# A change to a kernel

A Trainium2 kernel in raw Bass. Each change is traced through the code before it is run; then its result is given, and at the end why.

## The inputs

From the reference program:

~~~python
D_MODEL = 1024
BATCH = 1
SEQ = 1024
DEPTH = 1
DEC_BATCH = 8
DEC_SEQ = 1
PAST_LEN = 512
PAGE_SIZE = 128
HEAD_DIM = 64
DIL_GROUPS = ((128, 1), (512, 4), (2048, 16))
HEADS_PER_GROUP = 4
N_ATTN_HEADS = HEADS_PER_GROUP * len(DIL_GROUPS)
ATTN_W = N_ATTN_HEADS * HEAD_DIM
ATTN_OUT_W = HEADS_PER_GROUP * HEAD_DIM
STRIDE_STEPS = 128
CHUNK = 128
SG_GROUPS = 4
SG_GROUP_W = 128
SG_W = SG_GROUPS * SG_GROUP_W
D_FF = -(-8 * D_MODEL // (3 * 256)) * 256
IN_W = 3 * ATTN_W + 2 * SG_W + 2 * D_MODEL
EPS = 1e-6
SCALE = HEAD_DIM ** -0.5
NEG = -1e30
kernel_name = 'gated_dilated_attn_gmlp_decoder_step'
_drawn_inputs = setup_inputs
def setup_inputs(seed: int = 0) -> dict:
    key = jax.random.key(seed)
    ks = jax.random.split(key, 24)
    f32 = jnp.float32
    def nrm(k, shape, scale):
        return jax.random.normal(k, shape, f32) * scale
    def gain(k, shape):
        return 1.0 + 0.05 * jax.random.normal(k, shape, f32)
    cache_len = [min(w, PAST_LEN) for (w, _) in DIL_GROUPS]
    return {
        'x_prompt': nrm(ks[0], (BATCH, SEQ, D_MODEL), 1.0),
        'x_sample': nrm(ks[1], (DEC_BATCH, DEC_SEQ, D_MODEL), 1.0),
        'cache_win0': nrm(ks[2], (DEPTH, DEC_BATCH, cache_len[0], 2, HEADS_PER_GROUP, HEAD_DIM), 1.0),
        'cache_win1': nrm(ks[3], (DEPTH, DEC_BATCH, cache_len[1], 2, HEADS_PER_GROUP, HEAD_DIM), 1.0),
        'cache_win2': nrm(ks[4], (DEPTH, DEC_BATCH, cache_len[2], 2, HEADS_PER_GROUP, HEAD_DIM), 1.0),
        'g_mix_pre': gain(ks[5], (DEPTH, D_MODEL)),
        'g_mix_post': gain(ks[6], (DEPTH, D_MODEL)),
        'g_ffn_pre': gain(ks[7], (DEPTH, D_MODEL)),
        'g_ffn_post': gain(ks[8], (DEPTH, D_MODEL)),
        'w_in': nrm(ks[9], (DEPTH, D_MODEL, IN_W), D_MODEL ** -0.5),
        'ln_v_g': gain(ks[10], (DEPTH, SG_W)),
        'ln_v_b': nrm(ks[11], (DEPTH, SG_W), 0.02),
        'w_sg': nrm(ks[12], (DEPTH, SG_GROUPS, CHUNK, CHUNK), 0.5 * CHUNK ** -0.5),
        'b_sg': 1.0 + nrm(ks[13], (DEPTH, SG_GROUPS, CHUNK), 0.1),
        'w_proj_attn': nrm(ks[14], (DEPTH, ATTN_OUT_W, D_MODEL), ATTN_OUT_W ** -0.5),
        'w_proj_sg': nrm(ks[15], (DEPTH, SG_W, D_MODEL), SG_W ** -0.5),
        'w_out': nrm(ks[16], (DEPTH, D_MODEL, D_MODEL), D_MODEL ** -0.5),
        'w_gate': nrm(ks[17], (DEPTH, D_MODEL, D_FF), D_MODEL ** -0.5),
        'w_up': nrm(ks[18], (DEPTH, D_MODEL, D_FF), D_MODEL ** -0.5),
        'w_down': nrm(ks[19], (DEPTH, D_FF, D_MODEL), D_FF ** -0.5),
    }
def setup_inputs(seed=0):
    import zlib
    import numpy as np
    out = dict(_drawn_inputs(seed))
    spreads = {}
    factors = {'ln_v_b': 2.759}
    for name, (base, spread) in spreads.items():
        noise = np.random.default_rng([zlib.crc32(name.encode()), seed]).standard_normal(out[name].shape)
        drawn = base * np.exp(spread * noise) if base else spread * noise
        out[name] = __import__('jax').numpy.asarray(drawn.astype(out[name].dtype))
    for name, factor in factors.items():
        out[name] = (out[name] * factor).astype(out[name].dtype)
    return out
~~~

## The kernel

This version passes the check below. Parts that the changes do not touch are left out, as marked.

~~~python
from contextlib import ExitStack
import concourse.bass as bass
from concourse import mybir
ALU = mybir.AluOpType
ACT = mybir.ActivationFunctionType
F32 = mybir.dt.float32
F32R = mybir.dt.float32r
BF16 = mybir.dt.bfloat16
I32 = mybir.dt.int32
P = 128
D = 1024
KD = D // P
SEQ = 1024
NS = 8
NT = SEQ + NS
# ... lines 16 to 22 left out
KF = FF // P
# ... lines 24 to 31 left out
STAGES = [("uv", 8, 8), ("qkv0", 9, 9), ("pb", 4, 8), ("gb0", 4, 4), ("qkv1", 9, 9), ("gb1", 4, 4),
          ("ga", 6, 6), ("pa", 2, 8), ("gc", 2, 2), ("wo", 24, 0), ("ffn", 62, 80), ("tail", 6, 12)]
U0, M0 = {}, {}
_u = _m = 0
for _name, _nu, _nm in STAGES:
    U0[_name], M0[_name] = _u, _m
# ... lines 38 to 40 left out
FG = 4
ROUNDS = KF // FG
RG = (0, 3 * P, 6 * P)
NG = (3 * P, 3 * P, NT - 6 * P)
# ... lines 45 to 51 left out
    j, tg, u = HEAD[s // 2]
# ... lines 53 to 74 left out
def build(nc, A, O):
    ctx = ExitStack()
    sem = lambda name: ctx.enter_context(nc.semaphore(name))
    base = (nc.sbuf_base + 31) // 32 * 32
    RB = KD * NT * 4
    R = [base + RB * i for i in range(5)]
# ... lines 81 to 85 left out
    def at(name, shape, dt, off):
        n = 4 if dt in (F32, F32R, I32) else 2
        for s in shape[1:]:
            n *= s
        assert off + n <= nc.sbuf_usable_end, (name, off, n)
        return nc.alloc_sbuf_tensor_at(name, shape, dt, offset=off), off + (n + 31) // 32 * 32
    with ctx:
# ... lines 93 to 100 left out
        f_hi = [at(f"f_hi{g}", [P, KD, NG[g]], F32R, R[1] + 4 * KD * RG[g])[0] for g in range(3)]
        mb, _ = at("mb", [P, KD, NT], F32, R[2])
        m_hi, _ = at("m_hi", [P, KD, NT], F32R, R[2])
        a_hi, _o = at("a_hi", [P, FG, NT], F32R, R[2])
        a_lo, _ = at("a_lo", [P, FG, NT], F32R, _o)
        d_hi = [at(f"d_hi{i}", [P, 8 * P], F32R, R[2] + 2 * NT * 4 + 4096 * i)[0] for i in range(2)]
        d_lo = [at(f"d_lo{i}", [P, 8 * P], F32R, R[2] + (FG + 2) * NT * 4 + 4096 * i)[0] for i in range(2)]
# ... lines 108 to 144 left out
        ga, _o = at("ga", [P, 6, NT], F32, R4)
# ... lines 146 to 150 left out
        f_lo = [at(f"f_lo{g}", [P, KD, NG[g]], F32R, R[3] + 4 * KD * RG[g])[0] for g in range(3)]
# ... lines 152 to 183 left out
        t1b, _ = at("t1b", [P, D], F32, last1 + 4 * KD * NG[2] - 4096)
# ... lines 185 to 187 left out
        zc, _ = at("zc", [P, KD, NG[2]], F32, R[1] + 4 * KD * RG[1])
        two = [nc.alloc_psum_tensor(name, [P, 1024], F32) for name in ("bank", "bankC", "psAB", "psT")]
        half = [[x[:, 512 * i:512 * i + 512] for i in range(2)] for x in two]
        bank, psT = [half[0][0], half[0][1], half[1][0]], half[3]
# ... lines 192 to 195 left out
        psY = [bank, [psA, psB, psC]]
        psZ = [psT, psR]
        psZ = [psZ[t % 2] for t in range(7)] + [bank[0:2], [bank[2], psC]]
        psZ2 = [two[3 - t % 2] for t in range(7)] + two[0:2]
        psW = {8: 2, 6: 1, 7: 3}
        gbank = bank[0:2]
        psS = [[psA, psB], [psC, bank[2]]]
# ... lines 203 to 205 left out
        full = [sem(f"bank_full{i}") for i in range(3)]
# ... lines 207 to 212 left out
        x_sq, x_v, x_sd, x_h, x_t, x_hi, x_lo = [sem("x_" + s) for s in (
            "squared", "var", "sd", "scaled", "turned", "hi", "lo")]
        uv_s = sem("uv_copied")
        tril_s, ws_t, ws_c = sem("w_sg_masked"), sem("w_sg_turned"), sem("w_sg_copied")
        ln_u, ln_v, ln_t, ln_var, ln_sd, ln_n, ln_mix, ln_o, ln_hi, ln_lo, ln_w, ln_wt = [sem("ln_" + s) for s in (
            "gelu_u", "gelu_v", "turned", "var", "sd", "normalised", "mixed", "gated", "hi", "lo", "weighted", "wturned")]
# ... lines 219 to 236 left out
        y_full, y_free = [[sem(f"y1_{name}{h}") for h in range(2)] for name in ("full", "free")]
# ... lines 238 to 241 left out
        ff_h, ff_l = sem("ff_hi"), sem("ff_lo")
# ... lines 243 to 246 left out
        tgc = [slice(TG * t, TG * t + TG) for t in range(3)]
        tgf = [slice(RG[g], RG[g] + NG[g]) for g in range(3)]
        tok = [slice(P * t, P * t + rows_of(t)) for t in range(9)]
# ... lines 250 to 258 left out
        def _(sp):
# ... lines 260 to 325 left out
            for i in range(6):
                load_ga(U0["ga"] + i, i)
# ... lines 328 to 340 left out
            for g in range(3):
                for n in range(8):
# ... lines 343 to 345 left out
                    if 2 <= n < 5 and t < 8:
                        if t == 0:
                            sp.wait_ge(full[2], M0["wo"])
# ... lines 349 to 364 left out
            for i in range(1, ROUNDS):
# ... lines 366 to 369 left out
            for j in range(2):
                load_pair(u + 2 * j, ROUNDS, j)
            for j in range(2):
                load_w(u + 4 + j, j, chunks(wd, 512 * ROUNDS, 2, 512 * j, 512), 2)
# ... lines 374 to 389 left out
        def _(pe):
            mm = nc.tensor.matmul
# ... lines 392 to 394 left out
            def product3(out, par, ws, hi, lo, k, tg, first, last):
                mm(out[:, 0:TG], w_hi[par][:, ws], hi[:, k, tgc[tg]], start=first, stop=False)
                mm(out[:, 0:TG], w_hi[par][:, ws], lo[:, k, tgc[tg]], start=False, stop=False)
                return mm(out[:, 0:TG], w_lo[par][:, ws], hi[:, k, tgc[tg]], start=False, stop=last)
            def job(m, par, b, tg, kc, width, hi, lo, out=None, wait=True, aside=None):
                if wait:
                    pe.wait_ge(free[tg], m + 1)
                for k in range(kc):
                    if aside and k in aside:
                        aside[k]()
                    ws = slice(width * k + P * b, width * k + P * b + P)
                    ins = product3(out or bank[tg], par, ws, hi, lo, k, tg, k == 0, k == kc - 1)
                return ins.then_inc(full[tg], 1)
            def unit(u, m, par, kc, hi, lo, before=None, after=None, aside=None):
                pe.wait_ge(w_lo_s, u + 1)
                mb_ = 8 // kc
                for b in range(mb_):
                    for tg in range(3):
                        if before and b == 0:
                            before(tg)
                        job(m + b, par, b, tg, kc, P * mb_, hi, lo, aside=aside(tg) if aside else None)
# ... lines 416 to 418 left out
            def first_job(n):
# ... lines 420 to 425 left out
                job(j, j, 0, tg, 8, P, h_hi, h_lo, bank[n % 3], wait=False)
# ... lines 427 to 476 left out
            def ln_mixing(c):
                if c == 0:
                    pe.wait_ge(ws_c, 1)
                if c < 8:
# ... lines 481 to 483 left out
                    for g in range(4):
                        ins = mm(psA[:, P * g:P * g + P], vt[:, P * g:P * g + P], wsT[:, g, :], start=True, stop=True)
# ... lines 486 to 504 left out
            def attention(pair, U, M):
                def scores(T):
# ... lines 507 to 510 left out
                    own = slice(P * T, P * T + P)
                    near = slice(max(P * T - P, 0), P * T + P)
                    n0 = near.stop - near.start
                    for e in range(2):
                        hd = slice(HD * e, HD * e + HD)
                        mm(psS[e][0][:, 256 - n0:256], qk[hd, 0, own], qk[hd, 3, near], start=True, stop=True)
                    for g in (1, 2):
                        for e in range(2):
                            hd = slice(HD * e, HD * e + HD)
                            ins = mm(psS[e][1][:, w * (g - 1):w * g], qk[hd, g, own], qk[hd, 3 + g, 256 * r:256 * r + w],
# ... lines 521 to 542 left out
                def pv(T):
# ... lines 544 to 549 left out
                    for kind, values in enumerate((near, far)):
                        for a, t in enumerate(values):
                            for e in range(2):
                                hd = slice(HD * e, HD * e + HD)
                                ins = mm(psT[kind][hd, 3 * P:4 * P], vtok[:, t, hd], prT[:, e, b, :],
# ... lines 555 to 558 left out
                def gates(c0):
                    for c in range(c0, c0 + 3):
# ... lines 561 to 566 left out
                        ins = product3(gbank[q % 2], (U + q // 3) % 2, slice(P * k, P * k + P), h_hi, h_lo, k, q % 3,
                                       k == 0, k == KD - 1)
                        if k == KD - 1:
                            ins.then_inc(full[q % 3], 1)
# ... lines 571 to 610 left out
            def merge_step(pair, j, tg):
                if (j, tg) == (0, 1):
                    merge_near(pair)
                elif (j, tg) == (1, 0):
                    merge_place(pair)
                elif (j, tg) == (1, 2):
# ... lines 617 to 624 left out
            def sample_step(j, tg):
# ... lines 626 to 635 left out
                elif (j, tg) == (3, 0):
# ... lines 637 to 639 left out
                    for g in range(GROUPS):
                        for p in range(2):
                            out = psB[0:NS, 32 * g:32 * g + 32].rearrange("k (n s) -> k n s", s=4)[:, :, 2 * p:2 * p + 2]
                            ins = mm(out, sqkv[:, p, 3 + g, :], qz[:, p, g], start=True, stop=True)
                    ins.then_inc(s_self, 1)
                elif (j, tg) == (3, 2):
# ... lines 646 to 661 left out
            def sample_pv():
                pe.wait_ge(s_ptc, 3)
                pe.wait_ge(sv_in, 16 * 24)
                for q, ps in ((0, psB), (1, psC)):
                    for g in range(GROUPS - 1):
                        for c in range(4):
                            mm(ps[32 * c:32 * c + 32, 0:256], spT[:, g, :], cv[:, 3 * (4 * q + c) + g, :],
                               start=(g == 0), stop=False)
                for q, ps in ((0, psB), (1, psC)):
                    for c in range(4):
                        mm(ps[32 * c:32 * c + 32, 0:256], spT[0:32, 2, :], cv[0:32, 3 * (4 * q + c) + 2, :],
                           start=False, stop=True)
                for g in range(GROUPS):
                    ins = mm(psA[0:32, 256:512], spT[0:NS, 3 + g, :], svt[:, g, 1, :], start=(g == 0), stop=(g == 2))
# ... lines 676 to 686 left out
            for j in range(6):
                u = U0["ga"] + j
# ... lines 689 to 691 left out
                unit(u, M0["ga"] + j, u % 2, 8, h_hi, h_lo, after=after,
# ... lines 693 to 695 left out
                unit(u, M0["pa"] + 4 * j, u % 2, 2, oa_hi, oa_lo, before=lambda tg: pe.wait_ge(oa_s, tg + 1))
            for j in range(2):
                u = U0["gc"] + j
                unit(u, M0["gc"] + j, u % 2, 8, h_hi, h_lo)
            F_TURNS = [(5, 0), (5, 1), (5, 2), (6, 0), (6, 1), (6, 2), (7, 0), (7, 1)]
            def f_turn(g, k):
                if k == 0:
                    pe.wait_ge(f_tok, 3 * g + 3)
                if 8 * g + k >= 2:
                    pe.wait_ge(f_l, 8 * g + k - 1)
                for i in range(3):
                    rows = rows_of(3 * g + i)
                    ins = turn(psT[k % 2][:, P * i:P * i + rows], tb[g][i][0:rows, P * k:P * k + P])
                ins.then_inc(f_t, 1)
            def wo_tile(g, h, q, i, par):
                t = 3 * g + i
                out = psY[h][i][0:rows_of(t), :]
                for b in range(2):
                    k, ws = 2 * q + b, slice(512 * b, 512 * b + 512)
                    mm(out, m_hi[:, k, tok[t]], w_hi[par][:, ws], start=(k == 0), stop=False)
                    mm(out, m_lo[:, k, tok[t]], w_hi[par][:, ws], start=False, stop=False)
                    ins = mm(out, m_hi[:, k, tok[t]], w_lo[par][:, ws], start=False, stop=(k == KD - 1))
                return ins
            for g in range(3):
                for n in range(8):
                    h, q = n // 4, n % 4
                    u = U0["wo"] + 8 * g + n
                    pe.wait_ge(w_lo_s, u + 1)
                    if g == 0 and h == 0:
                        pe.wait_ge(m_l, 6 * q + 6)
                    for i in range(3):
                        if q == 0 and g:
                            pe.wait_ge(y_free[h], 3 * g - 2 + i)
                        elif q == 0 and h == 0:
                            pe.wait_ge(free[i], M0["ffn"] + 1)
                        ins = wo_tile(g, h, q, i, u % 2)
                        if q == 3:
                            ins.then_inc(y_full[h], 1)
                        elif i == 2:
                            ins.then_inc(wo_unit, 1)
                        if g and (n, i) in F_TURNS:
                            f_turn(g - 1, F_TURNS.index((n, i)))
            def f_job(out, par, tg, aside={}):
                for k in range(KD):
                    if k in aside:
                        f_turn(2, aside[k])
                    ws = slice(P * k, P * k + P)
                    for w, x in ((w_hi, f_hi), (w_hi, f_lo), (w_lo, f_hi)):
                        ins = mm(out[:, 0:NG[tg]], w[par][:, ws], x[tg][:, k, :], start=(k == 0 and w is w_hi and x is f_hi),
                                 stop=(k == KD - 1 and w is w_lo))
                ins.then_inc(full[tg], 1)
            def d_job(out, hi, lo, tg, kc, at):
                for k in range(kc):
                    ws = at(k)
                    mm(out[:, 0:NG[tg]], hi[:, ws], a_hi[:, k, tgf[tg]], start=(k == 0), stop=False)
# ... lines 751 to 756 stand in the diff
            ASIDE = {5: {1: 0, 4: 1, 7: 2}, 6: {1: 3, 4: 4, 7: 5}, 7: {1: 6, 4: 7}}
            for s in range(2 * len(HEAD)):
                j, tg, u, n = head_at(s)
                pe.wait_ge(w_lo_s, u + 1)
                if n < 2:
                    pe.wait_ge(f_l, 8 * (tg + 1))
                if s < 3:
                    pe.wait_ge(y_free[0], 7 + s)
                else:
                    wait_head(s - 3)
                f_job(bank[s % 3], u % 2, tg, ASIDE.get(s, {}))
            def gate_up(i, js):
                for j in js:
                    for e in range(2):
                        pe.wait_ge(w_lo_s, UF + 12 * i + 2 * j + e + 1)
                        for tg in range(3):
                            if isinstance(i, int) and i == 0 and (j, e) == (2, 0):
                                wait_head(9 + tg)
                            pe.wait_ge(free[tg], M0["ffn"] + 16 * i + 2 * j + e + 1)
                            f_job(bank[tg], e, tg)
            def down(i):
                for j in range(4):
                    pe.wait_ge(w_lo_s, UF + 12 * i + 8 + j + 1)
                    for b in range(2):
                        for tg in range(3):
                            if j == 0 and b == 0:
                                pe.wait_ge(ff_l, 12 * i + 9 + tg + 1)
                            pe.wait_ge(free[tg], M0["ffn"] + 16 * i + 8 + 2 * j + b + 1)
                            d_job(bank[tg], w_hi[j % 2], w_lo[j % 2], tg, 4,
                                  lambda k, b=b: slice(256 * k + P * b, 256 * k + P * b + P))
            gate_up(0, (2, 3))
            down(0)
            for i in range(1, ROUNDS):
                gate_up(i, range(FG))
                down(i)
            gate_up(ROUNDS, (0,))
            def z_turn_tile(t):
                pe.wait_ge(free[t // 3], M0["tail"] + 13)
                if 2 <= t < 7:
                    pe.wait_ge(z_e, t - 1)
                rows = rows_of(t)
                for k in range(KD):
                    ins = turn(psZ[t][k // 4][0:rows, P * (k % 4):P * (k % 4) + P], y2[:, k, tok[t]])
                ins.then_inc(z_turn, 1)
            for n, (kind, tg, b) in enumerate(TAIL):
                m = M0["tail"] + TAIL_AT[kind] + b
                if (kind, tg, b) == ("d", 1, 0):
                    z_turn_tile(0)
                    z_turn_tile(1)
                elif (kind, tg, b) == ("g", 2, 0):
                    z_turn_tile(2)
                elif (kind, tg, b) == ("u", 2, 0):
                    z_turn_tile(3)
                elif (kind, tg, b) == ("d", 2, 0):
                    z_turn_tile(4)
                elif (kind, tg, b) == ("d", 2, 1):
                    z_turn_tile(5)
                if n < 3:
                    pe.wait_ge(free[n], M0["tail"] + 3)
                else:
                    k0, tg0, b0 = TAIL[n - 3]
# ... lines 818 to 827 stand in the diff
                    f_job(bank[n % 3], par, tg)
            def z_scaled_turn(t):
                rows, c = rows_of(t), (P * (t - 6) if t < 8 else 2 * P)
                if t == 8:
                    pe.wait_ge(z_e, 6)
                    pe.wait_ge(z_c, KD)
                else:
                    pe.wait_ge(z_sq, 7 if t == 6 else 8)
                for k in range(KD):
                    ins = turn(half[psW[t]][k // 4][0:rows, P * (k % 4):P * (k % 4) + P], zc[:, k, c:c + rows])
                ins.then_inc(z_ct, 1)
            z_turn_tile(8)
            z_turn_tile(6)
            z_scaled_turn(8)
            z_turn_tile(7)
            z_scaled_turn(6)
            z_scaled_turn(7)
        def by4(ps, n=P):
            return ps.rearrange("p (k n) -> p k n", k=4)[:, :, 0:n]
        @block.scalar
        def _(act):
            fn = nc.scalar.activation
            def split(u, par, m_used):
                act.wait_ge(w_in_s[par], 16 * (u // 2 + 1) if isinstance(u, int) else u)
                if m_used is not None:
                    act.wait_ge(full[2], m_used)
                fn(w_hi[par][:], w_raw[par][:], ACT.Copy).then_inc(w_hi_s, 1)
            def split_in(u0, per, i, j, m_used):
                u = u0 + j + 2
                par = u % 2
                if isinstance(i, int):
                    u += per * i
                    if u < UNITS:
                        split(u, par, m_used)
                    return
                act.wait_ge(w_in_s[par], 16 * (u // 2 + 1) + 8 * per * i)
                act.wait_ge(full[2], m_used)
                fn(w_hi[par][:], w_raw[par][:], ACT.Copy).then_inc(w_hi_s, 1)
            def square(t):
                src, rows = (xin[t], P) if t < 8 else (xins, NS)
                act.wait_ge(x_in[t], 16)
                if t >= 6:
                    act.wait_ge(x_sq, t - 5)
                fn(uv[0:rows, 2 + t % 6, 0:D], src[0:rows, :], ACT.Square, accum_out=stat[0:rows, t:t + 1]).then_inc(x_sq, 1)
            def x_high(t):
                n = P if t < 8 else NS
                act.wait_ge(x_t, t + 1)
                for a in range(2):
                    fn(h_hi[:, 4 * a:4 * a + 4, P * t:P * t + n], by4(psX[t % 2][a][:, :], n), ACT.Copy).then_inc(x_hi, 1)
            def first_copies(tg, js=(0, 1)):
                for j in js:
                    act.wait_ge(full[tg], j + 1)
                    fn(uv[:, j, tgc[tg]], bank[(2 * tg + j) % 3][:, 0:TG], ACT.Copy).then_inc(free[tg], 1)
            def rms(t):
                rows = P if t < 8 else NS
                act.wait_ge(x_v, t + 1)
# ... lines 884 to 926 left out
            with act.Fori(1, 4) as i:
                for j in range(2):
                    for tg in range(3):
                        act.wait_ge(full[tg], 2 * i + j + 1)
                        fn(uv[:, 2 * i + j, tgc[tg]], bank[tg][:, 0:TG], ACT.Copy).then_inc(free[tg], 1)
                    split_in(0, 2, i, j, 2 * i + j + 1)
            def qkv_copy(pair, j, tg):
                act.wait_ge(full[tg], M0[f"qkv{pair}"] + j + 1)
                src = bank[tg][:, 0:TG]
# ... lines 936 to 939 left out
                elif j < 6:
# ... lines 941 to 954 left out
            def gelus(c):
                n = P if c < 8 else NS
                cols = slice(P * c, P * c + n)
# ... lines 958 to 979 left out
            with act.Fori(0, 2) as i:
                for j in range(2):
                    for b in range(2):
                        for tg in range(3):
                            m = 4 * i + 2 * j + b
                            act.wait_ge(full[tg], M0["pb"] + m + 1)
                            fn(mb[:, m, tgc[tg]], bank[tg][:, 0:TG], ACT.Copy, scale=0.5).then_inc(free[tg], 1)
                    split_in(U0["pb"], 2, i, j, M0["pb"] + 4 * i + 2 * j + 2)
            def attention(pair, U, M):
                def probs(T, e):
# ... lines 990 to 992 left out
                    for kind, cols in enumerate((slice(256 - n0, 256), slice(256, 256 + 2 * w))):
# ... lines 994 to 1008 left out
                def gate(q):
                    m, G = M + q // 3, 12 * pair + q
                    act.wait_ge(full[q % 3], m + 1)
# ... lines 1012 to 1028 left out
                        probs(T + 1, 1)
                    if T % 2:
                        gate((12 * T + 11) // KD)
            def merge_copy(pair):
                act.wait_ge(mg_t, 2 * pair + 1)
                fn(srow[:, 0:512], psA[0:4, :], ACT.Copy).then_inc(mg_a, 1)
            def merge_exp(pair):
                act.wait_ge(mg_r, pair + 1)
                fn(wt[:, 1:3], wt[:, 1:3], ACT.Exp).then_inc(mg_e, 1)
            def merge_in(pair, j, tg):
                if (j, tg) == (0, 1):
                    merge_copy(pair)
                elif (j, tg) == (1, 1):
                    merge_exp(pair)
            attention(0, U0["gb0"], M0["gb0"])
            for j in range(9):
                if j == 6:
                    act.wait_ge(kv_d, 16 * 26)
                for tg in range(3):
                    qkv_copy(1, j, tg)
                    merge_in(0, j, tg)
                split_in(U0["qkv1"], 0, 0, j, M0["qkv1"] + j + 1)
            kv_copy(1)
            attention(1, U0["gb1"], M0["gb1"])
            def oa_high(tg):
                act.wait_ge(mg_done, 4)
                act.wait_ge(s_kq, 24)
                fn(oa_hi[:, :, tgc[tg]], oaT[:, :, tgc[tg]], ACT.Copy).then_inc(oa_h, 1)
            act.wait_ge(kv_d, 16 * 52)
            for j in range(6):
                for tg in range(3):
                    if (j, tg) == (4, 0):
                        act.wait_ge(s_kq, 24)
                    act.wait_ge(full[tg], M0["ga"] + j + 1)
                    fn(ga[:, j, tgc[tg]], bank[tg][:, 0:TG], ACT.Tanh, scale=0.5).then_inc(free[tg], 1)
                    if (j, tg) == (3, 2):
                        act.wait_ge(s_ssr, 1)
                        fn(ssr[:, 0:312], ssr[:, 0:312], ACT.Exp, scale=SCALE, bias=stat[0:32, 53:54],
                           accum_out=stat[0:32, 54:55]).then_inc(s_exp, 1)
                    merge_in(1, j, tg)
                    if (j, tg) == (5, 1):
                        act.wait_ge(s_oa, 8)
                        oa_high(2)
                split_in(U0["ga"], 0, 0, j, M0["ga"] + j + 1)
                if j == 4:
                    oa_high(0)
                    oa_high(1)
            def m_part(k):
                return (ga[:, k // 3] if k < 18 else p67[:, k // 3 - 6])[:, tgc[k % 3]]
            def m_high(k):
                act.wait_ge(m_t, k + 1)
                fn(m_hi[:, k // 3, tgc[k % 3]], m_part(k), ACT.Copy).then_inc(m_h, 1)
            def pa_copy(k):
                act.wait_ge(full[k % 3], M0["pa"] + k // 3 + 1)
                fn(m_part(k), bank[k % 3][:, 0:TG], ACT.Copy).then_inc(free[k % 3], 1)
            for k in range(5):
                m_high(k)
            split_in(U0["pa"], 0, 0, 0, M0["pa"] + 4)
            for k in range(5, 8):
                m_high(k)
            for k in range(18, 24):
                pa_copy(k)
                m_high(k - 10)
            split_in(U0["pa"], 0, 0, 1, M0["pa"] + 8)
            for k in range(14, 18):
                m_high(k)
            for k in range(18, 24):
                j, tg = k // 3 - 6, k % 3
                act.wait_ge(full[tg], M0["gc"] + j + 1)
                if k >= 20:
                    act.wait_ge(ga_s, k - 19)
                fn(gt[:, k % 2, :], bank[tg][:, 0:TG], ACT.Tanh, scale=0.5).then_inc(free[tg], 1)
                if tg == 2:
                    split_in(U0["gc"], 0, 0, j, M0["gc"] + j + 1)
                m_high(k)
            def split_out(w):
                g, h, q = (w - 2) // 8, (w - 2) % 8 // 4, (w - 2) % 4
                if q == 3:
                    act.wait_ge(y_full[h], 3 * g + 3)
                else:
                    act.wait_ge(wo_unit, 6 * g + 3 * h + q + 1)
                split(U0["wo"] + w, w % 2, None)
            def y_first(g, i):
                t, rows, T = 3 * g + i, rows_of(3 * g + i), tb[g][i]
                act.wait_ge(y_full[0], t + 1)
                if t == 0:
                    act.wait_ge(s_out, 48)
                fn(T[0:rows, 512:D], bank[i][0:rows, :], ACT.Square, accum_out=stat[0:rows, i:i + 1])
                fn(T[0:rows, 0:512], bank[i][0:rows, :], ACT.Copy).then_inc(y_free[0], 1)
            def y_second(g):
                for i in range(3):
                    t, rows, T = 3 * g + i, rows_of(3 * g + i), tb[g][i]
                    act.wait_ge(y_full[1], t + 1)
                    act.wait_ge(y_free[0], t + 1)
                    fn(T[0:rows, 512:D], psY[1][i][0:rows, :], ACT.Square, accum_out=stat[0:rows, 3 + i:4 + i]).then_inc(y_sq, 1)
            def y_root(g):
                act.wait_ge(y_v, g + 1)
                fn(stat[:, 9:12], stat[:, 6:9], ACT.Sqrt, scale=1.0 / D, bias=stat[:, 62:63]).then_inc(y_sd, 1)
            def x1_square(g, i):
                t, rows = 3 * g + i, rows_of(3 * g + i)
                act.wait_ge(x1_s, t + 1)
                fn(tb[g][i][0:rows, :], x_rows(t), ACT.Square, accum_out=stat[0:rows, 15 + i:16 + i]).then_inc(x1_q, 1)
                act.wait_ge(x1_q, t + 1)
                fn(stat[0:rows, 18 + i:19 + i], stat[0:rows, 15 + i:16 + i], ACT.Sqrt, scale=1.0 / D, bias=stat[0:rows, 62:63]
                   ).then_inc(x1_sd, 1)
            def f_scale(g, i):
                t, rows = 3 * g + i, rows_of(3 * g + i)
                act.wait_ge(x1_r, t + 1)
                fn(tb[g][i][0:rows, :], x_rows(t), ACT.Copy, scale=stat[0:rows, 21 + i:22 + i]).then_inc(f_tok, 1)
            def f_high(g, k):
                act.wait_ge(f_t, 8 * g + k + 1)
                fn(f_hi[g][:, k, :], psT[k % 2][:, 0:NG[g]], ACT.Copy, scale=gains[:, k:k + 1]).then_inc(f_h, 1)
            def silu(m, tg, src, n):
                act.wait_ge(full[tg], m + 1)
                if n is not None:
                    act.wait_ge(ff_l, n)
                fn(sg[:, tgf[tg]], src[:, 0:NG[tg]], ACT.Silu).then_inc(free[tg], 1)
            def a_high(m, j, tg):
                act.wait_ge(free[tg], m + 2)
                fn(a_hi[:, j, tgf[tg]], sg[:, tgf[tg]], ACT.Copy).then_inc(ff_h, 1)
            for g in range(3):
                if g:
                    y_second(g - 1)
# ... lines 1152 to 1176 left out
            def head_silu(s):
                j, tg, u, n = head_at(s)
                silu(M0["ffn"] + n, tg, bank[s % 3], None if n < 2 else
# ... lines 1180 to 1183 left out
            def split_head(w, s):
                tg, n = head_at(s)[1], head_at(s)[3]
                act.wait_ge(full[tg], M0["ffn"] + n + 1)
# ... lines 1187 to 1220 left out
            def split_ff(i, j, m):
                u = UF + 12 * i + j + 2
                act.wait_ge(w_in_s[j % 2], 16 * ((UF + j + 2) // 2 + 1) + 96 * i)
                act.wait_ge(full[2], m + 1)
                fn(w_hi[j % 2][:], w_raw[j % 2][:], ACT.Copy).then_inc(w_hi_s, 1)
            def ffn_round(i, first):
                for j in range(first, FG):
                    m = M0["ffn"] + 16 * i + 2 * j
                    for tg in range(3):
                        silu(m, tg, bank[tg], 12 * i + 3 * j + tg - 2)
# ... lines 1231 to 1237 left out
            for i in range(1, ROUNDS):
                ffn_round(i, 0)
            M, G = M0["tail"], 12 * ROUNDS
            for tg in range(3):
                silu(M, tg, bank[tg], G + tg - 2)
            split_ff(ROUNDS, 0, M)
            for tg in range(3):
                a_high(M + 1, 0, tg)
            split_ff(ROUNDS, 1, M + 1)
            def split_down(j):
                act.wait_ge(w_in_s[j], 16 * ((U0["tail"] + 4) // 2 + 1))
                fn(d_hi[j][:], w_raw[j][:], ACT.Copy).then_inc(w_hi_s, 1)
            def at_bank(job):
                return bank[TAIL.index(job) % 3]
# ... lines 1252 to 1262 left out
            for tg in range(3):
# ... lines 1264 to 1266 left out
                elif tg == 2:
# ... lines 1268 to 1272 left out
                elif tg == 1:
# ... lines 1274 to 1280 left out
            for b in range(KD):
                act.wait_ge(free[2], M + 4 + b + 2)
                fn(zc[:, b, :], y2[:, b, tgf[2]], ACT.Copy, scale=gpost[:, b:b + 1]).then_inc(z_c, 1)
# ... lines 1284 to 1287 left out
        def _(dve):
# ... lines 1289 to 1297 left out
            def lo_in(u0, per, i, j):
                par = (u0 + j) % 2
                u = u0 + j + 2 + per * i
                if not isinstance(u, int) or u < UNITS:
                    lo_split(u, par)
            def x_low(t):
                n = P if t < 8 else NS
                for a in range(2):
                    dve.wait_ge(x_hi, 2 * t + a + 1)
                    hi = h_hi[:, 4 * a:4 * a + 4, P * t:P * t + n].bitcast(F32)
                    ins = v.tensor_tensor(h_lo[:, 4 * a:4 * a + 4, P * t:P * t + n], by4(psX[t % 2][a][:, :], n), hi, ALU.subtract)
# ... lines 1309 to 1356 left out
            with dve.Fori(0, 4) as i:
                for j in range(2):
                    lo_in(0, 2, i, j)
# ... lines 1360 to 1368 left out
            for c in range(9):
# ... lines 1370 to 1389 left out
                cols = slice(P * c, P * c + n)
# ... lines 1391 to 1399 left out
                lo_in(U0["qkv0"], 0, 0, c)
            kv_copy(0)
            with dve.Fori(0, 2) as i:
                for j in range(2):
                    lo_in(U0["pb"], 2, i, j)
            dve.wait_ge(masks_s, 1)
            def attention(pair, U, M):
# ... lines 1407 to 1420 left out
                def gated(q):
# ... lines 1422 to 1424 left out
                    if q % 3 == 2:
                        lo_in(U, 0, 0, q // 3)
# ... lines 1427 to 1468 left out
            def merge_sum(pair):
# ... lines 1470 to 1483 left out
                for h in range(2):
                    half = slice(512 * h, 512 * h + 512)
# ... lines 1486 to 1489 left out
            for j in range(9):
# ... lines 1491 to 1493 left out
                lo_in(U0["qkv1"], 0, 0, j)
# ... lines 1495 to 1503 left out
            for p in range(2):
                for e in range(2):
                    hd = slice(HD * e, HD * e + HD)
# ... lines 1507 to 1515 left out
                v.tensor_tensor(oa_lo[:, :, tgc[tg]], oaT[:, :, tgc[tg]], oa_hi[:, :, tgc[tg]].bitcast(F32), ALU.subtract
                                ).then_inc(oa_s, 1)
            def k_scores(kk):
                n, g = kk // 3, kk % 3
                ck = CKEYS[g]
                dve.wait_ge(sk_in[kk % 8], 16 * (kk // 8 + 1))
                dve.wait_ge(sq_in[n % 3], 16 * (n // 3 + 1))
                if kk >= 2:
                    dve.wait_ge(s_sc, kk - 1)
                v.tensor_tensor(kq[0:ck, kk % 2, :], kraw[0:ck, kk % 8, :], qb[n % 3][0:ck, 256 * g:256 * g + 256], ALU.mult).then_inc(s_kq, 1)
                dve.wait_ge(s_kq, kk + 1)
                v.tensor_reduce(sst[0:ck, 0, 32 * g + 4 * n:32 * g + 4 * n + 4],
                                kq[0:ck, kk % 2, :].rearrange("p (s d) -> p s d", d=HD), mybir.AxisListType.X, ALU.add
                                ).then_inc(s_sc, 1)
            merge_copy(1)
            merge_weights(1)
            for j in range(6):
                for kk in range(max(8 * j - 8, 0), min(8 * j, 24)):
                    if kk == 2:
                        merge_factors(1)
                    if kk == 8:
                        merge_sum(1)
                    k_scores(kk)
                if j == 3:
                    dve.wait_ge(s_self, 1)
                    v.tensor_copy(sst[0:NS, 1, :], psB[0:NS, 0:96]).then_inc(s_sst, 1)
                    dve.wait_ge(s_rows, 1)
                    dve.wait_ge(masks_s, 2)
                    st.link(v.tensor_copy(ssr[:, 0:288], psC[0:32, 0:288]))
                    st.link(v.tensor_tensor(ssr[:, 288:312], psC[0:32, 288:312], smask[:].rearrange("p g n -> p (g n)"), ALU.add))
                    st.link(v.reduce_max(stat[0:32, 55:56], ssr[:, 0:312], mybir.AxisListType.X))
                    v.tensor_scalar(stat[0:32, 53:54], stat[0:32, 55:56], -SCALE, None, ALU.mult).then_inc(s_ssr, 1)
                    dve.wait_ge(s_exp, 1)
                    st.link(v.reciprocal(stat[0:32, 56:57], stat[0:32, 54:55]))
                    v.tensor_scalar(ssr[:, 0:312], ssr[:, 0:312], stat[0:32, 56:57], None, ALU.mult).then_inc(s_pn, 1)
                    lo_in(U0["ga"], 0, 0, j)
                    dve.wait_ge(s_pt, 1)
                    v.tensor_copy(spT[:, 0:2, :].rearrange("p g n -> p (g n)"), psA[:, 0:64]).then_inc(s_ptc, 1)
                    v.tensor_copy(spT[0:32, 2, :], psA[0:32, 64:96]).then_inc(s_ptc, 1)
                    v.tensor_copy(spT[0:NS, 3:6, :].rearrange("p g n -> p (g n)"), psA[0:NS, 96:192]).then_inc(s_ptc, 1)
                if j == 4:
                    dve.wait_ge(s_pv, 1)
                    v.tensor_copy(ov[:, 0], psB[:, 0:256]).then_inc(s_ov, 1)
                    v.tensor_copy(ov[:, 1], psC[:, 0:256]).then_inc(s_ov, 1)
                    v.tensor_copy(ssr[:, 0:256], psA[0:32, 256:512]).then_inc(s_ov, 1)
                if j == 5:
                    oa_low(0)
                    oa_low(1)
                    dve.wait_ge(s_ot, 1)
                    st.link(v.tensor_copy(sst[:, 0, 0:64], psT[1][:, 0:64]))
                    for p in range(2):
                        for q in range(2):
                            for e in range(2):
                                hd, at_n = slice(HD * e, HD * e + HD), SEQ + 4 * q
                                first = P * (2 * q + p) + 16 * q + 2 * p + e
                                own = 32 * p + 16 * q + 2 * p + e
# ... lines 1572 to 1578 stand in the diff
            def merge_product(k):
                if k < 18:
                    dve.wait_ge(full[k % 3], M0["pa"] + k // 3 + 1)
                    v.scalar_tensor_tensor(m_part(k), m_part(k), 1.0, bank[k % 3][:, 0:TG], ALU.add, ALU.mult
                                           ).then_inc(free[k % 3], 1)
                else:
                    dve.wait_ge(free[k % 3], M0["gc"] + k // 3 - 6 + 2)
                    v.scalar_tensor_tensor(m_part(k), gt[:, k % 2, :], 1.0, m_part(k), ALU.add, ALU.mult).then_inc(ga_s, 1)
            def merge_total(k):
                if k < 18:
                    dve.wait_ge(free[k % 3], M0["pa"] + k // 3 + 2)
# ... lines 1590 to 1602 stand in the diff
            for k in range(18, 24):
                merge_product(k)
                merge_total(k)
                if k % 3 == 2:
                    lo_in(U0["gc"], 0, 0, k // 3 - 6)
            dve.wait_ge(gains_s, 1)
            def lo_out(w):
                lo_split(U0["wo"] + w, w % 2)
            def y_var(g):
                dve.wait_ge(y_sq, 3 * g + 3)
                v.tensor_tensor(stat[:, 6:9], stat[:, 0:3], stat[:, 3:6], ALU.add).then_inc(y_v, 1)
            def y_factor(g):
                dve.wait_ge(y_sd, g + 1)
                st.link(v.reciprocal(stat[:, 12:15], stat[:, 9:12]))
            def x1_term(g, i):
                t, rows, T = 3 * g + i, rows_of(3 * g + i), tb[g][i]
                if t == 0:
                    dve.wait_ge(row_in, 16)
                r = stat[0:rows, 12 + i:13 + i]
                st.mark(v.scalar_tensor_tensor(T[0:rows, 0:512], T[0:rows, 0:512], r, grow[0:rows, 0:512], ALU.mult, ALU.mult))
                v.scalar_tensor_tensor(T[0:rows, 512:D], psY[1][i][0:rows, :], r, grow[0:rows, 512:D], ALU.mult, ALU.mult
                                       ).then_inc(y_free[1], 1)
            def x1_add(g, i):
                t, rows, T = 3 * g + i, rows_of(3 * g + i), tb[g][i]
                dve.wait_ge(xr_in[t], 16)
                dve.wait_ge(y_free[1], t + 1)
                v.tensor_tensor(x_rows(t), x_rows(t), T[0:rows, :], ALU.add).then_inc(x1_s, 1)
            def x1_factor(g, i):
                t, rows = 3 * g + i, rows_of(3 * g + i)
                dve.wait_ge(x1_sd, t + 1)
                v.reciprocal(stat[0:rows, 21 + i:22 + i], stat[0:rows, 18 + i:19 + i]).then_inc(x1_r, 1)
            def f_low(g, k):
                dve.wait_ge(f_h, 8 * g + k + 1)
                v.scalar_tensor_tensor(f_lo[g][:, k, :], psT[k % 2][:, 0:NG[g]], gains[:, k:k + 1],
                                       f_hi[g][:, k, :].bitcast(F32), ALU.mult, ALU.subtract).then_inc(f_l, 1)
            def product(m, tg, src):
                dve.wait_ge(full[tg], m + 1)
                dve.wait_ge(free[tg], m + 1)
                v.tensor_tensor(sg[:, tgf[tg]], src[:, 0:NG[tg]], sg[:, tgf[tg]], ALU.mult).then_inc(free[tg], 1)
            def y2_add(m, c, tg, src, first=False):
                dve.wait_ge(full[tg], m + 1)
                part = y2[:, c, tgf[tg]]
                if first:
                    v.tensor_copy(part, src[:, 0:NG[tg]]).then_inc(free[tg], 1)
                else:
                    v.tensor_tensor(part, part, src[:, 0:NG[tg]], ALU.add).then_inc(free[tg], 1)
            for g in range(3):
                if g:
                    y_var(g - 1)
                    lo_out(8 * g + 1)
                    y_factor(g - 1)
                    x1_term(g - 1, 0)
                    x1_add(g - 1, 0)
                lo_out(8 * g + 2)
                if g:
                    x1_term(g - 1, 1)
# ... lines 1659 to 1675 left out
            def head_product(s):
                j, tg, u, n = head_at(s)
                product(M0["ffn"] + n, tg, bank[s % 3])
# ... lines 1679 to 1706 left out
            def ffn_round(i, first):
                for j in range(first, FG):
                    lo_split(UF + 12 * i + 2 * j + 2, 0)
                    for tg in range(3):
                        product(M0["ffn"] + 16 * i + 2 * j + 1, tg, bank[tg])
                    lo_split(UF + 12 * i + 2 * j + 3, 1)
                for j in range(4):
                    for b in range(2):
                        for tg in range(3):
                            y2_add(M0["ffn"] + 16 * i + 8 + 2 * j + b, 2 * j + b, tg, bank[tg],
# ... lines 1717 to 1719 left out
            for i in range(1, ROUNDS):
# ... lines 1721 to 1723 left out
            for tg in range(3):
                product(M + 1, tg, bank[tg])
            lo_split(U + 3, 1)
            def lo_down(j):
                dve.wait_ge(w_hi_s, U + 5 + j)
                v.tensor_tensor(d_lo[j][:], w_raw[j][:], d_hi[j][:].bitcast(F32), ALU.subtract).then_inc(w_lo_s, 1)
            def at_bank(job):
                return bank[TAIL.index(job) % 3]
# ... lines 1732 to 1792 left out
        def _(pool):
# ... lines 1794 to 1845 left out
            def m_part(k):
                return (ga[:, k // 3] if k < 18 else p67[:, k // 3 - 6])[:, tgc[k % 3]]
# ... lines 1848 to 1851 left out
            def a_low(j, tg, g3):
                pool.wait_ge(ff_h, g3 + 1)
                g_.tensor_tensor(a_lo[:, j, tgf[tg]], sg[:, tgf[tg]], a_hi[:, j, tgf[tg]].bitcast(F32),
                                 ALU.subtract).then_inc(ff_l, 1)
# ... lines 1856 to 1860 left out
            for i in range(1, ROUNDS):
# ... lines 1862 to 1864 left out
            for tg in range(3):
                a_low(0, tg, 12 * ROUNDS + tg)
# ... lines 1867 to 1870 left out
            for tg in range(3):
                a_low(1, tg, 12 * ROUNDS + 3 + tg)
# ... lines 1873 to 1898 left out
~~~

## The check

Each version is built for the chip and then run in the instruction-level simulator with its race detector on. The run must end, and the outputs must be finite and agree with the reference within bounds. A version can fail by a data race, a semaphore race, a deadlock, NaN or inf, wrong values, a read of memory that it has not written, or a refusal by the build. The simulator fills memory that was never written with NaN and refuses most reads of bytes that still belong to an earlier tile. The race detector takes semaphore waits and drains, with what follows from them, as order. Queue order serves between TensorE's matmuls and transposes, except in the row-tile case below; on another engine it does not order a compute instruction's write after an earlier compute instruction's read, whatever the distance. It also counts as data races, when nothing orders them, two engines on one PSUM bank and 32-partition quadrant, reads included; two matmuls from different row tiles of one tiling mode into one bank and quadrant; and two Pool instructions in which different Q7 cores both read or both write the same 16 partitions, the cores being counted from each operand's start partition. A wait on an engine's compute instruction covers its earlier compute instructions. Most reads of SBUF or PSUM bytes last written under another tensor's name are refused, padding included.

## Change 1, to the kernel above

~~~diff
--- before.py
+++ after.py
@@ -751,6 +751,17 @@
                     mm(out[:, 0:NG[tg]], hi[:, ws], a_lo[:, k, tgf[tg]], start=False, stop=False)
                     ins = mm(out[:, 0:NG[tg]], lo[:, ws], a_hi[:, k, tgf[tg]], start=False, stop=(k == kc - 1))
                 ins.then_inc(full[tg], 1)
+            def d_first(out, hi, lo, tg, at, high, low):
+                for k in range(2):
+                    ws = at(k)
+                    if k:
+                        pe.wait_ge(ff_h, high)
+                    mm(out[:, 0:NG[tg]], hi[:, ws], a_hi[:, k, tgf[tg]], start=(k == 0), stop=False)
+                    mm(out[:, 0:NG[tg]], lo[:, ws], a_hi[:, k, tgf[tg]], start=False, stop=False)
+                    if k:
+                        pe.wait_ge(ff_l, low)
+                    ins = mm(out[:, 0:NG[tg]], hi[:, ws], a_lo[:, k, tgf[tg]], start=False, stop=(k == 1))
+                ins.then_inc(full[tg], 1)
             def wait_head(s):
                 tg, n = head_at(s)[1], head_at(s)[3]
                 pe.wait_ge(free[tg], M0["ffn"] + n + 2)
@@ -818,10 +829,12 @@
                     pe.wait_ge(free[tg0], M0["tail"] + TAIL_AT[k0] + b0 + 2)
                 if kind == "d":
                     pe.wait_ge(w_lo_s, U0["tail"] + 5 + b // 4)
+                    ws = lambda k, b=b: slice(512 * k + P * (b % 4), 512 * k + P * (b % 4) + P)
                     if b == 0:
-                        pe.wait_ge(ff_l, 12 * ROUNDS + 3 + tg + 1)
-                    d_job(bank[n % 3], d_hi[b // 4], d_lo[b // 4], tg, 2,
-                          lambda k, b=b: slice(512 * k + P * (b % 4), 512 * k + P * (b % 4) + P))
+                        pe.wait_ge(ff_l, 12 * ROUNDS + 3)
+                        d_first(bank[n % 3], d_hi[0], d_lo[0], tg, ws, 12 * ROUNDS + 3 + tg + 1, 12 * ROUNDS + 3 + tg + 1)
+                    else:
+                        d_job(bank[n % 3], d_hi[b // 4], d_lo[b // 4], tg, 2, ws)
                 else:
                     par = "gu".index(kind)
                     pe.wait_ge(w_lo_s, U0["tail"] + 3 + par)
@@ -1572,7 +1585,7 @@
                                 v.tensor_tensor(oaT[hd, p, at_n:at_n + 4], psT[0][hd, first:first + 109:36],
                                                 sst[hd, 0, own:own + 13:4], ALU.add).then_inc(s_oa, 1)
                     oa_low(2)
-                if j != 3:
+                if j not in (3, 5):
                     lo_in(U0["ga"], 0, 0, j)
             def m_part(k):
                 return (ga[:, k // 3] if k < 18 else p67[:, k // 3 - 6])[:, tgc[k % 3]]
@@ -1590,13 +1603,17 @@
                 else:
                     dve.wait_ge(ga_s, k - 17)
                 v.scalar_tensor_tensor(m_part(k), m_part(k), 0.5, mb[:, k // 3, tgc[k % 3]], ALU.mult, ALU.add).then_inc(m_t, 1)
+            totals = 0
             for k in range(18):
                 merge_product(k)
-                if k % 2:
-                    merge_total(k // 2)
-                if k == 15:
+                if k == 1:
+                    lo_in(U0["ga"], 0, 0, 5)
+                elif k == 13:
                     lo_in(U0["pa"], 0, 0, 0)
-            for k in range(9, 18):
+                elif k % 2 and k not in (3, 15):
+                    merge_total(totals)
+                    totals += 1
+            for k in range(totals, 18):
                 merge_total(k)
                 if k == 14:
                     lo_in(U0["pa"], 0, 0, 1)
~~~

### Trace

1. Hunks in order.
 - Hunk 1 adds `d_first` on TensorE. It reads `d_hi`, `d_lo`, `a_hi`, `a_lo`, writes one bank, waits `ff_h` and `ff_l` inside the job, and increments `full[tg]`.
 - Hunk 2 sends tail "d" jobs with b == 0 to `d_first`, with a first wait of `ff_l >= 12 * ROUNDS + 3`. Other b keep `d_job`.
 - Hunk 3 drops `lo_in(U0["ga"], 0, 0, 5)` from the j loop on VectorE (`w_lo`, `w_lo_s`).
 - Hunk 4 reorders the k loop on VectorE. `lo_in(ga, 5)` goes to k == 1, `lo_in(pa, 0)` moves from k == 15 to k == 13, and totals are counted by `totals`, skipping k = 1, 3, 13 and 15.

2. Hunk 1, arithmetic and flags. At k = 0 the order is hi·a_hi with start=True, lo·a_hi, hi·a_lo. At k = 1 it is the same three products with start=False, and the last has stop=True. That is the same set of six products as `d_job` with kc = 2, in another order inside each k. Only the first carries start, so nothing clears the sum midway. The operands keep their types and shapes, and the output is still `out[:, 0:NG[tg]]` in one bank.

3. Hunk 1, are the inner waits enough? Pool issues `a_low(0, tg, 12 * ROUNDS + tg)` for three tg, then `a_low(1, tg, 12 * ROUNDS + 3 + tg)`. Each waits `ff_h >= g3 + 1` and increments `ff_l`. The first wait, `ff_l >= 12R + 3`, covers all three a_lo[0] writes and through Pool's waits the a_hi[0] writes. For k = 1 and tg = 1, the wait `ff_h >= 12R + 5` is the very value Pool requires before it reads a_hi[1, tg 1], and `ff_l >= 12R + 5` is the completion of that a_low. The printed lines raise `ff_h` only in `a_high` on ScalarE and `ff_l` only in `a_low` on Pool, so each threshold is met by one ordered stream.

4. Hunk 2, do later jobs lose an order? The old job waited `ff_l >= 12R + 3 + tg + 1` at its start; the new one reaches the same value before its last matmul. Jobs with b >= 1 of that tg follow on the TensorE queue and so inherit it. `d_hi[0]` and `d_lo[0]` equal index b // 4 at b = 0, and the wait on `w_lo_s` stays in front. The lambda binds b. No new wait goes beyond what the old one implied, so no cycle arises here.

5. Aliasing in the tail. `d_hi` starts at R[2] + 2·NT·4 = R[2] + 8256, past a_hi rows 0 and 1. `d_lo` sits likewise past a_lo rows 0 and 1. The k = 0 and 1 rows read by `d_first` are therefore apart from both.

6. Hunk 3: which unit does the moved split serve? `lo_in(u0, per, i, j)` has `u = u0 + j + 2 + per * i`, so ga with j = 5 gives U0["ga"] + 7 = U0["pa"] + 1, the second pa unit. Products k = 0 and 1 come from pa job m = 0 in the first unit, whose low half is `lo_in(ga, 4)` at j = 4, still in place. A pa unit has mb_ = 8 // 2 = 4 jobs, so k = 0..11 use unit 0 and k = 12..23 use unit 1. With the split at k = 1 the second unit is available long before k = 12. Its high half is ScalarE's `split_in(U0["ga"], 0, 0, 5, M0["ga"] + 6)`, which precedes every `m_high`. The move starves nothing.

7. Hunk 4, run by hand. k = 0: product. k = 1: product, `lo_in(ga, 5)`. k = 3: product only. k = 5: total 0. k = 7: total 1. k = 9: total 2. k = 11: total 3. k = 13: product, then `lo_in(U0["pa"], 0, 0, 0)`. k = 15: product only. k = 17: total 4. Then totals 5 to 17 follow. Every total is run once and after its own product, so the values are unaffected.

8. Does `lo_in(pa, 0)` at k = 13 have its high half by then? It serves u = U0["pa"] + 2, the first gc unit. The body of `lo_split` is left out. Its printed twin `lo_down` waits `w_hi_s >= U + 5 + j` for unit U + 4 + j, that is u + 1, and then subtracts the high half. A low split needs that high half, so the wait here is for `w_hi_s` = U0["pa"] + 3.

9. Who raises `w_hi_s` to U0["pa"] + 3? ScalarE runs `for k in range(5): m_high(k)` and only then `split_in(U0["pa"], 0, 0, 0, M0["pa"] + 4)`. `m_high(k)` has `act.wait_ge(m_t, k + 1)`, so `m_high(4)` requires m_t = 5. `m_t` is incremented by `merge_total` on VectorE, once per total.

10. The counts meet badly. When VectorE reaches k = 13, totals 0, 1, 2 and 3 have run, so m_t is 4. ScalarE passes `m_high(0)` to `m_high(3)` and stands at `m_high(4)`, waiting for 5. The split for U0["pa"] + 2 lies behind it in ScalarE's stream. VectorE stands in `lo_split`, waiting for that split, with total 4 behind it at k = 17. Before the change totals 0..7 preceded the split at k = 15, so m_t was 8 and ScalarE had gone through.

11. Could anything else break the cycle? The previous ScalarE split, ga j = 5, is for U0["pa"] + 1 and leaves `w_hi_s` at U0["pa"] + 2, one short. TensorE does not raise `m_t`, and Pool's work on m follows the totals and high parts. VectorE does reach k = 13: products 12 and 13 need pa unit 1, which step 6 supplies, and the banks are freed by the products themselves. Each engine runs its own stream in order, so total 4 cannot overtake the blocked wait.

12. Weighing. The tail change with `d_first` closes on `ff_h` and `ff_l`, and the later split of pa unit 1 closes as well. The moved gc split comes one total too early: ScalarE needs five totals before it produces the high half and VectorE has issued four. The cycle depends on no timing, so it should come on every schedule, before the tail is reached. The one unseen piece is the wait inside `lo_split`; without it there would be a race instead, which the passing kernel makes unlikely. The forecast is a deadlock between VectorE and ScalarE in the pa stage.

Verdict before the run: it deadlocks (chance of passing: 3 in 100).

### Result

The version deadlocked.

~~~text
DeadlockException: Deadlock detected!
simulate(): machine quiescent with 65 timeline(s) still parked — deadlock:
  core 0 I-11741: parked on SemWait { wait: SyncWait { sync_type: semaphore, id: 210, ant_name: Some("m_sum"), wait_mode: sem_ge_imm, wait_value: Some(5), wait_reg: None }, receive_overhead_ns: 8 }
  core 0 I-13725: parked on SemWait { wait: SyncWait { sync_type: semaphore, id: 102, ant_name: Some("w_hi_done"), wait_mode: sem_ge_imm, wait_value: Some(47), wait_reg: None }, receive_overhead_ns: 7 }
  core 0 I-14768: parked on SemWait { wait: SyncWait { sync_type: semaphore, id: 211, ant_name: Some("m_hi"), wait_mode: sem_ge_imm, wait_value: Some(5), wait_reg: None }, receive_overhead_ns: 35 }
[cut]
~~~

## Trying a fix

Steps 9 and 10 found it: ScalarE's m_sum wait for 5 is `m_high(4)`; w_hi_done 47 is U0["pa"] + 3 on VectorE. The m_hi wait for 5 is likely Pool's; the list is cut. A fifth total must precede k == 13; dropping 3 from the skip supplies it.

~~~diff
--- before.py
+++ after.py
@@ -1611,5 +1611,5 @@
                 elif k == 13:
                     lo_in(U0["pa"], 0, 0, 0)
-                elif k % 2 and k not in (3, 15):
+                elif k % 2 and k != 15:
                     merge_total(totals)
                     totals += 1
~~~

Totals 0 to 4 now run at k = 3, 5, 7, 9 and 11, so m_t is 5 before k = 13; `m_high(4)` passes and ScalarE splits the first gc unit. Total 5 runs at k = 17 and the last loop starts at 6, so each total runs once, and the split at 14 stays. Products precede their totals. The remaining risk is a fault in the tail that the deadlock hid; its printed waits close, which leaves the odds good. Chance of passing: 90 in 100.

The patched version passed the check.

The run confirms that a fifth total before k == 13 ends the cycle; it was not run on a chip. The patch cures the fault and gives up only the change's skip of k = 3. Another place, not run, is ScalarE's `for k in range(5)`: `split_in` placed before `m_high(4)` would need four totals. The tail hunks passed only together with the rest. That the `m_hi` wait is Pool's remains a guess at left-out lines.

## Why change 1 failed

In-order streams and semaphore thresholds decide the case: where the maker of an awaited signal first needs increments from the waiting stream, that stream must issue them before it waits for the signal. The code gives the rule. Eight totals ahead of the split protected these lines before. The Trainium skill's architecture page has engines with their own instruction streams, synchronised only by semaphores, so a chip would hang likewise.

The trace in hindsight. The forecast was right. Step 10 decided it, and steps 9 and 11 supply the other side; those steps hold.

Step 8 inferred the wait in the left-out `lo_split` from `lo_down`; the `w_hi_done` wait settles that doubt. Step 4's order of later "d" jobs rests on the left-out `TAIL`, and step 11's word on Pool on left-out lines. The deadlocked run does not settle the tail hunks. The patched version keeps `d_first`, so its pass under the check answers for them in the simulator, together with the rest.

To carry over. When a wait is moved earlier in a stream that also raises a counted semaphore, or some of those increments are moved behind the wait, recount the increments issued before it and compare them with what the other engine must see before it makes the awaited signal.
